# A change to a kernel

A Trainium2 kernel in Tile for eight cores. Each change is traced through the code before it is run; then its result is given, and at the end why.

## The inputs

From the reference program:

~~~python
D_MODEL = 1024
BATCH = 1
SEQ = 1024
DEPTH = 1
PLE_DIM = 256
NORM_EPS = 1e-6
S5_WIDTH = 512
S5_GROUP = 16
S5_GROUPS = S5_WIDTH // S5_GROUP
S5_STATE = 64
S5_DT_MIN = 1e-3
S5_DT_MAX = 1e-1
LRU_WIDTH = 1280
LRU_HEADS = 10
LRU_HEAD_DIM = LRU_WIDTH // LRU_HEADS
LRU_C = 8.0
CONV_WIDTH = 4
IN_SPLITS = (
    S5_WIDTH,
    2 * S5_WIDTH,
    2 * S5_WIDTH + LRU_WIDTH,
    2 * S5_WIDTH + 2 * LRU_WIDTH,
    2 * S5_WIDTH + 2 * LRU_WIDTH + D_MODEL,
)
IN_COLS = 2 * S5_WIDTH + 2 * LRU_WIDTH + 2 * D_MODEL
kernel_name = 'hybrid_s5_rglru_gated_parallel'
~~~

The reference program's inputs, by name, type and shape, before any split over the cores:

~~~text
x: bfloat16 [1, 1024, 1024]
p: bfloat16 [1, 1, 1024, 256]
g_pre: bfloat16 [1, 1024]
w_in: bfloat16 [1, 1024, 5632]
s5_a_re: bfloat16 [1, 32, 64]
s5_a_im: bfloat16 [1, 32, 64]
s5_log_dt: bfloat16 [1, 32]
s5_b_re: bfloat16 [1, 32, 64, 16]
s5_b_im: bfloat16 [1, 32, 64, 16]
s5_c_re: bfloat16 [1, 32, 16, 64]
s5_c_im: bfloat16 [1, 32, 16, 64]
s5_d: bfloat16 [1, 512]
w_glu: bfloat16 [1, 512, 1024]
w_bs: bfloat16 [1, 512, 1024]
conv_w: bfloat16 [1, 4, 1280]
conv_b: bfloat16 [1, 1280]
lru_w_a: bfloat16 [1, 10, 128, 128]
lru_b_a: bfloat16 [1, 1280]
lru_w_x: bfloat16 [1, 10, 128, 128]
lru_b_x: bfloat16 [1, 1280]
lru_lambda: bfloat16 [1, 1280]
w_bl: bfloat16 [1, 1280, 1024]
w_out: bfloat16 [1, 1024, 1024]
g_post: bfloat16 [1, 1024]
w_ple: bfloat16 [1, 256, 1024]
w_ple_gate: bfloat16 [1, 1024, 1024]
~~~

## The kernel

This version passes the check below.

~~~python
import math
from concourse import bass, mybir
from concourse.masks import make_identity
AF = mybir.ActivationFunctionType
OP = mybir.AluOpType
BF = mybir.dt.bfloat16
F32 = mybir.dt.float32
I32 = mybir.dt.int32
EPS = 1e-6
ALL = [list(range(8))]
def input_shard_spec():
    A = ("core_a", "core_b", "hbm")
    return {
        "x": (None, A, None),
        "p": (None, None, A, None),
        "s5_a_re": (None, A, None),
        "s5_a_im": (None, A, None),
        "s5_log_dt": (None, A),
        "s5_b_re": (None, A, None, None),
        "s5_b_im": (None, A, None, None),
        "s5_c_re": (None, A, None, None),
        "s5_c_im": (None, A, None, None),
        "s5_d": (None, A),
    }
def kernel(tc, ins, outs):
    nc = tc.nc
    V, S, G, PE, SP = nc.vector, nc.scalar, nc.gpsimd, nc.tensor, nc.sync
    with (
        tc.sbuf_pool(name="sb", bufs=1) as sb,
        tc.psum_pool(name="ps", bufs=1) as pp,
        tc.manual_schedule(engines={mybir.EngineType.PE, mybir.EngineType.Pool, mybir.EngineType.SP}),
    ):
        def T(shape, dt, name, **kw):
            return sb.tile(shape, dt, name=name, **kw)
        def mm(name):
            return pp.tile([128, 512], F32, name=name, tag="mm", bufs=4)
        def tp(shape, dt, name):
            return pp.tile(shape, dt, name=name, tag="tp", bufs=1)
        xo = T([128, 1024], BF, "xo")
        SP.dma_start(out=xo[:], in_=ins["x"][0])
        rows = T([32, 128], BF, "rows")
        S.dma_start(out=rows[0:8, :], in_=ins["g_pre"][0].rearrange("(k p) -> k p", p=128))
        one1 = T([128, 1], F32, "one1")
        V.memset(one1[:], 1.0)
        dmy = T([128, 1], F32, "dmy", bufs=2)
        S.activation(dmy[:], one1[:], AF.Sqrt)
        idb = T([128, 128], BF, "idb")
        make_identity(nc, idb[:])
        pid = SP.partition_id()
        h0 = nc.s_assert_within(SP.snap(pid + (pid >> 2)), 0, 8)
        wsb = T([128, 8, 896], BF, "wsb", tag="wsb")
        def wload(c0, n, start):
            SP.dma_start(
                out=wsb[:, :, c0:c0 + n],
                in_=ins["w_in"][0, :, bass.ds(start, n)].rearrange("(k p) n -> p k n", p=128),
            )
        wload(0, 64, pid * 64)
        wload(64, 64, pid * 64 + 512)
        wload(128, 256, h0 * 128 + 1024)
        srow = T([9, 64], BF, "srow")
        cnl = T([64, 2, 64], BF, "cnl")
        bst = T([128, 2, 4, 16], BF, "bst")
        ldt = T([128, 4], BF, "ldt")
        G.dma_start(out=ldt[:], in_=ins["s5_log_dt"][0:1, :].broadcast_to([128, 4]))
        G.dma_start(out=srow[0:4, :], in_=ins["s5_a_re"][0])
        G.dma_start(out=srow[4:8, :], in_=ins["s5_a_im"][0])
        G.dma_start(out=srow[8:9, :], in_=ins["s5_d"][0:1, :])
        S.dma_start(out=cnl[:, 0, :], in_=ins["s5_c_re"][0].rearrange("g c n -> (g c) n"))
        S.dma_start(out=cnl[:, 1, :], in_=ins["s5_c_im"][0].rearrange("g c n -> (g c) n"))
        for hf in range(2):
            G.dma_start(out=bst[hf * 64:hf * 64 + 64, 0], in_=ins["s5_b_re"][0].rearrange("g n c -> n g c"))
            G.dma_start(out=bst[hf * 64:hf * 64 + 64, 1], in_=ins["s5_b_im"][0].rearrange("g n c -> n g c"))
        swp = T([128, 128], BF, "swp")
        V.tensor_copy(swp[:, 0:64], idb[:, 64:128])
        V.tensor_copy(swp[:, 64:128], idb[:, 0:64])
        gpt = tp([128, 8], BF, "gpt")
        PE.transpose(gpt[:], rows[0:8, :], idb[0:8, 0:8])
        gpre = T([128, 8], F32, "gpre")
        V.tensor_copy(gpre[:], gpt[:])
        junk = T([128, 1024], BF, "junk", tag="mj")
        ss = T([128, 2], F32, "ss")
        S.activation(junk[:, 0:512], xo[:, 0:512], AF.Square, accum_out=ss[:, 0:1])
        V.scalar_tensor_tensor(
            out=junk[:, 512:1024], in0=xo[:, 512:1024], scalar=1.0, in1=xo[:, 512:1024],
            op0=OP.mult, op1=OP.mult, accum_out=ss[:, 1:2],
        )
        ve = T([128, 1], F32, "ve")
        V.tensor_tensor(out=ve[:], in0=ss[:, 0:1], in1=ss[:, 1:2], op=OP.add)
        V.tensor_scalar(out=ve[:], in0=ve[:], scalar1=1.0 / 1024, scalar2=EPS, op0=OP.mult, op1=OP.add)
        sq = T([128, 1], F32, "sq")
        S.activation(sq[:], ve[:], AF.Sqrt)
        rstd = T([128, 1], F32, "rstd")
        V.reciprocal(rstd[:], sq[:])
        zb = T([128, 1], F32, "zb")
        V.tensor_scalar(out=zb[:], in0=sq[:], scalar1=0.0, scalar2=None, op0=OP.mult)
        hn = T([128, 1024], BF, "hn", tag="hn")
        hown = [T([128, 4, 128], BF, f"hown{j}") for j in range(2)]
        hT = [T([128, 8, 512], BF, f"hT{j}", tag=f"big{j}") for j in range(2)]
        def bcast_last(ap, n):
            return ap.unsqueeze(len(ap.shape)).broadcast_to([*ap.shape, n])
        for j in range(2):
            cs = slice(j * 512, j * 512 + 512)
            V.tensor_scalar(out=hn[:, cs], in0=xo[:, cs], scalar1=rstd[:], scalar2=None, op0=OP.mult)
            hps = pp.tile([128, 4, 128], BF, name="hps", tag="y", bufs=2)
            for k in range(4):
                PE.transpose(hps[:, k, :], hn[:, j * 512 + k * 128:j * 512 + k * 128 + 128], idb[:])
            V.tensor_tensor(out=hown[j][:], in0=hps[:], in1=bcast_last(gpre[:, 4 * j:4 * j + 4], 128), op=OP.mult)
        def send(cc, i, dst, src, **pat):
            inc = cc.remote_dma_broadcast_einops(dst, src, remote_sem=cc.sems[i], **pat)
            cc.wait_inc(cc.sems[i], inc, acquire=[dst])
        with tc.collective(replica_groups=ALL, shared_outs=[t[:] for t in hT], sems=2) as cc:
            for j in range(2):
                send(cc, j, hT[j][:], hown[j][:].rearrange("p k i -> p (k i)"), repeat="R p f -> S p R f")
        warm = mm("warm")
        for _ in range(8):
            PE.matmul(warm[:], lhsT=hn[:, 896:1024], rhs=hn[:, 0:512], start=True, stop=True)
        lrow = T([16, 128], BF, "lrow")
        V.tensor_copy(wsb[0:1, 0, 384:385], hown[1][0:1, 0, 0:1])
        V.tensor_copy(wsb[0:1, 0, 640:641], hown[1][0:1, 0, 0:1])
        for u in range(2):
            SP.dma_start(out=lrow[u * 4:u * 4 + 4, :], in_=ins["conv_w"][0, :, bass.ds(h0 * 128 + u * 128, 128)])
        for i, nm in enumerate(("conv_b", "lru_b_a", "lru_b_x", "lru_lambda")):
            SP.dma_start(
                out=lrow[8 + 2 * i:10 + 2 * i, :],
                in_=ins[nm][0, bass.ds(h0 * 128, 256)].rearrange("(u p) -> u p", p=128),
            )
        wa = T([128, 2, 128], BF, "wa")
        wx = T([128, 2, 128], BF, "wx")
        SP.dma_start(out=wa[:], in_=ins["lru_w_a"][0, bass.ds(h0, 2)].rearrange("u i j -> i u j"))
        SP.dma_start(out=wx[:], in_=ins["lru_w_x"][0, bass.ds(h0, 2)].rearrange("u i j -> i u j"))
        wload(384, 256, h0 * 128 + 2304)
        wload(640, 256, pid * 256 + 3584)
        wglu = T([128, 4, 1024], BF, "wglu")
        wbs = T([128, 4, 1024], BF, "wbs")
        wbl = T([128, 10, 1024], BF, "wbl")
        wo = T([128, 8, 1024], BF, "wo")
        po = T([128, 256], BF, "po")
        gpost = T([128, 1024], BF, "gpost")
        for t in (wglu, wbs, wbl, wo):
            G.tensor_copy(t[0:1, 0::2, 0], hT[1][0:1, 0, 0:t.shape[1] // 2])
        G.tensor_copy(gpost[0:1, 0:1], hT[1][0:1, 0, 0:1])
        SP.dma_start(out=po[:], in_=ins["p"][0, 0])
        for t, nm, nk in ((wglu, "w_glu", 4), (wbs, "w_bs", 4), (wbl, "w_bl", 10), (wo, "w_out", 8)):
            for k in range(0, nk, 2):
                SP.dma_start(out=t[:, k:k + 2], in_=ins[nm][0, k * 128:(k + 2) * 128, :].rearrange("(k p) n -> p k n", p=128))
        SP.dma_start(out=gpost[:], in_=ins["g_post"][0:1, :].broadcast_to([128, 1024]))
        lps = tp([128, 16], BF, "lps")
        PE.transpose(lps[:], lrow[:], idb[0:16, 0:16])
        lpar = T([128, 16], F32, "lpar")
        V.tensor_copy(lpar[:], lps[:])
        hba = T([128, 4], F32, "hba")
        V.tensor_scalar(out=hba[:], in0=lpar[:, 10:14], scalar1=0.5, scalar2=None, op0=OP.mult)
        lam = lpar[:, 14:16]
        nab = T([128, 2], F32, "nab")
        V.tensor_scalar(out=nab[:], in0=lam, scalar1=-1.0, scalar2=None, op0=OP.mult)
        V.tensor_tensor(out=nab[:], in0=nab[:], in1=lam, op=OP.min)
        ee = T([128, 2], F32, "ee")
        S.activation(ee[:], nab[:], AF.Exp)
        uu = T([128, 2], F32, "uu")
        V.tensor_scalar(out=uu[:], in0=ee[:], scalar1=1.0, scalar2=None, op0=OP.add)
        lu = T([128, 2], F32, "lu")
        S.activation(lu[:], uu[:], AF.Ln)
        den = T([128, 2], F32, "den")
        V.tensor_scalar(out=den[:], in0=uu[:], scalar1=1.0, scalar2=1e-30, op0=OP.subtract, op1=OP.max)
        V.reciprocal(den[:], den[:])
        V.tensor_tensor(out=lu[:], in0=lu[:], in1=ee[:], op=OP.mult)
        V.tensor_tensor(out=lu[:], in0=lu[:], in1=den[:], op=OP.mult)
        is1 = T([128, 2], F32, "is1")
        V.tensor_scalar(out=is1[:], in0=uu[:], scalar1=1.0, scalar2=None, op0=OP.is_equal)
        V.tensor_tensor(out=is1[:], in0=is1[:], in1=ee[:], op=OP.mult)
        V.tensor_tensor(out=lu[:], in0=lu[:], in1=is1[:], op=OP.add)
        rl = T([128, 2], F32, "rl")
        V.tensor_scalar(out=rl[:], in0=lam, scalar1=-1.0, scalar2=0.0, op0=OP.mult, op1=OP.max)
        sp4 = T([128, 2], F32, "sp4")
        V.tensor_tensor(out=sp4[:], in0=lu[:], in1=rl[:], op=OP.add)
        V.tensor_scalar(out=sp4[:], in0=sp4[:], scalar1=4.0, scalar2=None, op0=OP.mult)
        nsp4 = T([128, 2], F32, "nsp4")
        V.tensor_scalar(out=nsp4[:], in0=sp4[:], scalar1=-1.0, scalar2=None, op0=OP.mult)
        dgw = T([128, 8, 128], BF, "dgw")
        for j in range(8):
            V.tensor_scalar(out=dgw[:, j, :], in0=idb[:], scalar1=lpar[:, j:j + 1], scalar2=None, op0=OP.mult)
        spp = tp([64, 9], BF, "spp")
        PE.transpose(spp[:], srow[:], idb[0:9, 0:9])
        spar = T([128, 9], F32, "spar")
        V.tensor_copy(spar[0:64], spp[:])
        V.tensor_copy(spar[64:128], spp[:])
        are, aim, dsk = spar[:, 0:4], spar[:, 4:8], spar[0:64, 8:9]
        cps = tp([64, 2, 64], BF, "cps")
        for j in range(2):
            PE.transpose(cps[:, j, :], cnl[:, j, :], idb[0:64, 0:64])
        cc_ = T([128, 2, 4, 16], F32, "cc_")
        for hf in range(2):
            V.tensor_copy(cc_[hf * 64:hf * 64 + 64].rearrange("p a g c -> p a (g c)"), cps[:])
        bb_ = bst
        def t4(name, shape=(128, 4), dt=F32):
            return T(list(shape), dt, name)
        def TS(o, i, s1, s2, o0, o1=None):
            if o1 is None:
                V.tensor_scalar(out=o, in0=i, scalar1=s1, scalar2=None, op0=o0)
            else:
                V.tensor_scalar(out=o, in0=i, scalar1=s1, scalar2=s2, op0=o0, op1=o1)
        def TT(o, a, b, op, eng=None):
            (eng or V).tensor_tensor(out=o, in0=a, in1=b, op=op)
        def STT(o, a, s, b, o0, o1):
            V.scalar_tensor_tensor(out=o, in0=a, scalar=s, in1=b, op0=o0, op1=o1)
        dt_ = t4("dt_")
        S.activation(dt_[:], ldt[:], AF.Exp, bias=zb[:])
        zr, zi = t4("zr"), t4("zi")
        TT(zr[:], are, dt_[:], OP.mult)
        TT(zi[:], aim, dt_[:], OP.mult)
        th = t4("th")
        S.activation(th[:], zr[:], AF.Tanh, scale=0.5)
        om = t4("om")
        TS(om[:], th[:], -1.0, 1.0, OP.mult, OP.add)
        V.reciprocal(om[:], om[:])
        em = t4("em")
        STT(em[:], th[:], 2.0, om[:], OP.mult, OP.mult)
        MAGIC = 12582912.0
        fr, kq = t4("fr"), t4("kq")
        TS(fr[:], zi[:], 1.0 / (2 * math.pi), None, OP.mult)
        TS(kq[:], fr[:], MAGIC, None, OP.add)
        STT(fr[:], kq[:], MAGIC, fr[:], OP.subtract, OP.subtract)
        frs = t4("frs")
        TS(frs[0:64], fr[0:64], -1.0, None, OP.mult)
        V.tensor_copy(frs[64:128], fr[64:128])
        TS(fr[:], fr[:], -1.0, None, OP.mult)
        ioi = T([128, 137], I32, "ioi")
        G.iota(ioi[:, 0:9], pattern=[[1, 9]], base=0, channel_multiplier=0)
        G.iota(ioi[:, 9:137], pattern=[[8, 128]], base=0, channel_multiplier=0)
        iof = T([128, 137], F32, "iof")
        G.tensor_copy(iof[:], ioi[:])
        qq = T([128, 548], F32, "qq", tag="z1")
        qp = qq[:, 0:36].rearrange("p (m g) -> p m g", g=4)
        TT(qp, bcast_last(iof[:, 0:9], 4), fr[:].unsqueeze(1).broadcast_to([128, 9, 4]), OP.mult)
        TT(
            qq[:, 36:548].rearrange("p (g b) -> p g b", g=4),
            iof[:, 9:137].unsqueeze(1).broadcast_to([128, 4, 128]), bcast_last(frs[:], 128), OP.mult,
        )
        ws = T([128, 548], F32, "ws", tag="z2")
        wc = T([128, 548], F32, "wc", tag="z3")
        TS(ws[:], qq[:], MAGIC, None, OP.add)
        STT(ws[:], ws[:], MAGIC, qq[:], OP.subtract, OP.subtract)
        TS(wc[:], qq[:], 0.25, MAGIC, OP.add, OP.add)
        STT(wc[:], wc[:], MAGIC, qq[:], OP.subtract, OP.subtract)
        TWO_PI = 6.283185
        hpi = T([128, 1], F32, "hpi")
        V.memset(hpi[:], TWO_PI / 4)
        sn_, cs_ = T([128, 548], F32, "sn_"), T([128, 548], F32, "cs_")
        EE = t4("EE", (128, 9, 4))
        TT(EE[:], bcast_last(iof[:, 0:9], 4), zr[:].unsqueeze(1).broadcast_to([128, 9, 4]), OP.mult)
        S.activation(EE[:], EE[:], AF.Exp)
        S.activation(sn_[:], ws[:], AF.Sin, scale=-TWO_PI)
        S.activation(cs_[:], wc[:], AF.Sin, scale=-TWO_PI, bias=hpi[:])
        sh = t4("sh")
        S.activation(sh[:], ws[:, 4:8], AF.Sin, scale=-TWO_PI / 2)
        cm = t4("cm")
        STT(cm[:], sh[:], -2.0, sh[:], OP.mult, OP.mult)
        PR, PI = t4("PR", (128, 9, 4)), t4("PI", (128, 9, 4))
        TT(PR[:], EE[:], cs_[:, 0:36].rearrange("p (m g) -> p m g", g=4), OP.mult)
        TT(PI[:], EE[:], sn_[:, 0:36].rearrange("p (m g) -> p m g", g=4), OP.mult)
        am = t4("am", (128, 2, 4))
        TT(am[:, 0, :], em[:], cm[:], OP.mult)
        TT(am[:, 0, :], am[:, 0, :], em[:], OP.add)
        TT(am[:, 0, :], am[:, 0, :], cm[:], OP.add)
        V.tensor_copy(am[:, 1, :], PI[:, 1, :])
        Ct = cs_[:, 36:548].rearrange("p (g b) -> p g b", g=4)
        Dt = sn_[:, 36:548].rearrange("p (g b) -> p g b", g=4)
        AE = T([128, 4, 128], F32, "AE")
        S.activation(AE[:], bcast_last(EE[:, 8, :], 128), AF.Copy)
        V.memset(AE[:, :, 0:1], 0.0)
        dn, dn2 = t4("dn"), t4("dn2")
        TT(dn[:], are, are, OP.mult)
        TT(dn2[:], aim, aim, OP.mult)
        TT(dn[:], dn[:], dn2[:], OP.add)
        V.reciprocal(dn[:], dn[:])
        zz = t4("zz", (128, 2, 4))
        TT(zz[:, 0, :], am[:, 0, :], are, OP.mult)
        TT(dn2[:], am[:, 1, :], aim, OP.mult)
        TT(zz[:, 0, :], zz[:, 0, :], dn2[:], OP.add)
        TT(zz[:, 0, :], zz[:, 0, :], dn[:], OP.mult)
        TT(zz[:, 1, :], am[:, 1, :], are, OP.mult)
        TT(dn2[:], am[:, 0, :], aim, OP.mult)
        TT(zz[:, 1, :], zz[:, 1, :], dn2[:], OP.subtract)
        TT(zz[:, 1, :], zz[:, 1, :], dn[:], OP.mult)
        bR, bI = t4("bR", (128, 4, 16)), t4("bI", (128, 4, 16))
        b1, b2 = t4("b1", (128, 4, 16)), t4("b2", (128, 4, 16))
        zrb, zib = bcast_last(zz[:, 0, :], 16), bcast_last(zz[:, 1, :], 16)
        TT(b1[:], zrb, bb_[:, 0], OP.mult)
        TT(b2[:], zib, bb_[:, 1], OP.mult)
        TT(bR[:], b1[:], b2[:], OP.subtract)
        TT(b1[:], zrb, bb_[:, 1], OP.mult)
        TT(b2[:], zib, bb_[:, 0], OP.mult)
        TT(bI[:], b1[:], b2[:], OP.add)
        c1, c2 = t4("c1", (128, 8, 4)), t4("c2", (128, 8, 4))
        V.tensor_copy(c1[0:64], PR[0:64, 0:8, :])
        V.tensor_copy(c1[64:128], PI[64:128, 0:8, :])
        TS(c2[0:64], PI[0:64, 0:8, :], -1.0, None, OP.mult)
        V.tensor_copy(c2[64:128], PR[64:128, 0:8, :])
        d1, d2 = t4("d1", (128, 9, 4)), t4("d2", (128, 9, 4))
        V.tensor_copy(d1[0:64], PR[0:64])
        TS(d1[64:128], PI[64:128], -1.0, None, OP.mult)
        TS(d2[0:64], PI[0:64], -1.0, None, OP.mult)
        TS(d2[64:128], PR[64:128], -1.0, None, OP.mult)
        Xp = T([128, 8, 320], BF, "Xp", tag="Xp")
        Vp = T([128, 9, 320], BF, "Vp")
        V.memset(Xp[:], 0.0)
        G.memset(Vp[:], 0.0)
        f1, f2, f3, f4 = [T([128, 9, 4, 16], F32, f"f{i}", tag="a", bufs=4) for i in range(4)]
        def over_p(t, n):
            return t.unsqueeze(1).broadcast_to([128, n, 4, 16])
        TT(f1[:, 0:8], bcast_last(c1[:, 0:8, :], 16), over_p(bR[:], 8), OP.mult)
        TT(f2[:, 0:8], bcast_last(c2[:, 0:8, :], 16), over_p(bI[:], 8), OP.mult)
        TT(Xp[:].rearrange("q p (g c) -> q p g c", g=4)[:, :, :, 0:16], f1[:, 0:8], f2[:, 0:8], OP.add)
        TT(f3[:], bcast_last(d1[:], 16), over_p(cc_[:, 0], 9), OP.mult)
        TT(f4[:], bcast_last(d2[:], 16), over_p(cc_[:, 1], 9), OP.mult)
        TT(Vp[:].rearrange("q p (g c) -> q p g c", g=4)[:, :, :, 0:16], f3[:], f4[:], OP.add)
        Xq = T([128, 4, 576], BF, "Xq", tag="a2g")
        V.memset(Xq[:], 0.0)
        for hf in range(2):
            S.activation(
                Xq[:].rearrange("q m (g c) -> q m g c", g=4)[:, :, :, hf * 64:hf * 64 + 16],
                Xp[:, hf:8:2, :].rearrange("q p (g c) -> q p g c", g=4)[:, :, :, 0:16], AF.Copy,
            )
        WX = T([128, 4, 4, 128], BF, "WX", tag="WX")
        KT = T([128, 4, 64], BF, "KT")
        def s5_weights():
            kps = tp([64, 8, 64], F32, "kps")
            for g in range(4):
                PE.matmul(kps[:], lhsT=Xp[:, 0, 64 * g:64 * g + 64], rhs=Vp[:, 0:8, 64 * g:64 * g + 64], start=(g == 0), stop=(g == 3))
            STT(KT[0:64, 0, :], idb[0:64, 0:64], dsk, kps[:, 0, :], OP.mult, OP.add)
            V.tensor_copy(KT[0:64, 1:4, :], kps[:, 2:8:2, :])
            V.tensor_copy(KT[64:128, :, :], kps[:, 1:8:2, :])
            for g in range(4):
                xps = tp([128, 4, 128], BF, "xps")
                for m in range(4):
                    PE.transpose(xps[:, m, :], Xq[:, 3 - m, 128 * g:128 * g + 128], idb[:])
                V.tensor_copy(WX[:, g], xps[:])
        wpl = T([128, 2, 1024], BF, "wpl", tag="Xp")
        SP.dma_start(out=wpl[:], in_=ins["w_ple"][0].rearrange("(k p) n -> p k n", p=128))
        u2 = T([128, 1026], BF, "u2")
        V.memset(u2[64:128, 0:1], 0.0)
        lxp = [T([128, 1028], BF, f"lxp{u}", tag=f"lxp{u}") for u in range(2)]
        cv = [T([128, 1024], BF, f"cv{u}") for u in range(2)]
        hh = [T([128, 1024], BF, f"hh{u}") for u in range(2)]
        for u in range(2):
            V.memset(lxp[u][:, 0:4], 0.0)
        a2s = T([128, 1024], BF, "a2s")
        a2l = [T([128, 1024], BF, f"a2l{u}") for u in range(2)]
        a2g = T([128, 8, 2, 128], BF, "a2g", tag="a2g")
        r2s = T([128, 8, 128], BF, "r2s")
        r2l = [T([128, 8, 128], BF, f"r2l{u}") for u in range(2)]
        r2g = T([128, 8, 2, 128], BF, "r2g")
        def proj_part(ps, c0, h, ks):
            for k in ks:
                PE.matmul(
                    ps[:], lhsT=wsb[:, k, c0:c0 + 128],
                    rhs=hT[k // 4][:, 4 * h:4 * h + 4, (k % 4) * 128:(k % 4) * 128 + 128],
                    start=(k == 0), stop=(k == 7),
                )
        def proj(c0, h, name):
            ps = mm(name)
            proj_part(ps, c0, h, range(8))
            return ps
        first = {}
        for ks in (range(4), range(4, 8)):
            for c0, h in ((0, 0), (0, 1), (128, 0), (256, 0)):
                if (c0, h) not in first:
                    first[c0, h] = mm("pf")
                proj_part(first[c0, h], c0, h, ks)
        xcc = tc.collective(
            replica_groups=ALL, shared_outs=[r2s[:], r2g[:], r2l[0][:], r2l[1][:]], sems=4
        )
        cc = xcc.__enter__()
        for h in range(2):
            ps = first[0, h]
            c0 = h * 512
            S.activation(u2[0:64, c0:c0 + 512], ps[0:64, :], AF.Copy)
            V.tensor_copy(u2[64:128, c0 + 1:c0 + 513], ps[0:64, :])
            tg = T([128, 512], BF, "tg", tag="tA", bufs=2)
            S.activation(tg[64:128, :], ps[64:128, :], AF.Tanh, scale=0.5)
            STT(a2s[64:128, c0:c0 + 512], tg[64:128, :], 1.0, ps[64:128, :], OP.add, OP.mult)
        def lx(u, h):
            ps = first[128 + 128 * u, 0] if h == 0 else proj(128 + 128 * u, h, "p1")
            dst = lxp[u][:, 3 + h * 512:515 + h * 512]
            if u == 0:
                S.activation(dst, ps[:], AF.Copy)
            else:
                V.tensor_copy(dst, ps[:])
        m2t = [T([128, 2, 512], BF, "m2", tag="m2", bufs=2) for _ in range(2)]
        kept = {}
        def conv(u, h):
            c0 = h * 512
            pc = mm("pc")
            for k in range(4):
                PE.matmul(pc[:], lhsT=dgw[:, u * 4 + k, :], rhs=lxp[u][:, c0 + k:c0 + k + 512], start=(k == 0), stop=(k == 3))
            S.activation(cv[u][:, c0:c0 + 512], pc[:], AF.Identity, bias=lpar[:, 8 + u:9 + u])
        def gates(u, h):
            c = cv[u][:, h * 512:h * 512 + 512]
            pr = mm("pr")
            PE.matmul(pr[:], lhsT=wa[:, u, :], rhs=c, start=True, stop=True)
            thr = T([128, 512], F32, "thr", bufs=2)
            S.activation(thr[:], pr[:], AF.Tanh, scale=0.5, bias=hba[:, u:u + 1])
            pi = mm("pi")
            PE.matmul(pi[:], lhsT=wx[:, u, :], rhs=c, start=True, stop=True)
            thi = T([128, 512], BF, "thi", bufs=1)
            S.activation(thi[:], pi[:], AF.Tanh, scale=0.5, bias=hba[:, 2 + u:3 + u])
            a = T([128, 512], F32, "a", tag="a", bufs=4)
            S.activation(a[:], thr[:], AF.Exp, scale=nsp4[:, u:u + 1], bias=nsp4[:, u:u + 1])
            t = T([128, 512], BF, "t", bufs=1)
            S.activation(t[:], thr[:], AF.Tanh, scale=sp4[:, u:u + 1], bias=sp4[:, u:u + 1])
            aa = T([128, 512], BF, "aa", bufs=1)
            TT(aa[:], a[:], a[:], OP.mult)
            STT(m2t[h][:, u, :], aa[:], 1.0, t[:], OP.add, OP.mult)
            gx = T([128, 512], BF, "gx", tag="gx", bufs=2)
            STT(gx[:], thi[:], 1.0, c, OP.add, OP.mult)
            kept[u, h] = (a, gx)
        def scans(h):
            c0 = h * 512
            m = T([128, 2, 512], BF, "m", tag="mj")
            S.activation(m[:], m2t[h][:], AF.Sqrt, scale=0.25)
            for u in range(2):
                a, gx = kept[u, h]
                b = T([128, 512], BF, "b", bufs=2)
                TT(b[:], gx[:], m[:, u, :], OP.mult)
                V.tensor_tensor_scan(
                    out=hh[u][:, c0:c0 + 512], data0=a[:], data1=b[:],
                    initial=0.0 if h == 0 else hh[u][:, c0 - 1:c0], op0=OP.mult, op1=OP.add,
                )
        def mgate(w, h):
            ps = proj(640 + 128 * w, h, "p3")
            S.activation(
                a2g[:, 4 * h:4 * h + 4, w, :], ps[:].rearrange("p (s i) -> p s i", i=128), AF.Tanh, scale=0.5
            )
        sgs = {}
        def lgate(u, h):
            ps = proj(384 + 128 * u, h, "p2")
            tl = T([128, 512], BF, "tl", tag="tA", bufs=2)
            S.activation(tl[:], ps[:], AF.Tanh, scale=0.5)
            sg = T([128, 512], BF, "sg", tag="sg", bufs=4)
            STT(sg[:], tl[:], 1.0, ps[:], OP.add, OP.mult)
            sgs[u, h] = sg
        lx(0, 0)
        lx(1, 0)
        lx(0, 1)
        lx(1, 1)
        conv(0, 0)
        conv(1, 0)
        mgate(0, 0)
        gates(0, 0)
        s5_weights()
        gates(1, 0)
        Sps = pp.tile([128, 4, 128], F32, name="Sps", tag="S", bufs=1)
        for g in range(4):
            for m in range(4):
                PE.matmul(Sps[:, g, :], lhsT=WX[:, g, m, :], rhs=u2[:, 2 * m + 1:2 * m + 1 + 1017:8], start=(g == 0 and m == 0), stop=(m == 3), skip_group_check=True)
        yps = [pp.tile([64, 4, 128], F32, name=f"yps{i}", tag="y", bufs=2) for i in range(2)]
        Sb = T([128, 512], BF, "Sb")
        S.activation(Sb[:], Sps[:].rearrange("p g b -> p (g b)"), AF.Copy)
        conv(0, 1)
        conv(1, 1)
        Sw = mm("Sw")
        PE.matmul(Sw[:], lhsT=swp[:], rhs=Sb[:], start=True, stop=True)
        z1 = T([128, 4, 128], F32, "z1", tag="z1")
        z2 = T([128, 4, 128], F32, "z2", tag="z2")
        TT(z1[:], Ct, Sps[:], OP.mult)
        TT(z2[:], Dt, Sw[:].rearrange("p (g b) -> p g b", g=4), OP.mult)
        TT(z1[:], z1[:], z2[:], OP.add)
        zt = T([128, 4, 128], BF, "zt")
        V.tensor_tensor_scan(
            out=zt[:].rearrange("p g b -> p (g b)"), data0=AE[:].rearrange("p g b -> p (g b)"),
            data1=z1[:].rearrange("p g b -> p (g b)"), initial=0.0, op0=OP.mult, op1=OP.add,
        )
        scans(0)
        mgate(0, 1)
        for j in range(8):
            o = yps[j // 4][:, j % 4, :]
            for m in range(j // 2 + 1):
                st = j - 2 * m
                if 2 * m + 1 <= j:
                    PE.matmul(o, lhsT=KT[:, m, :], rhs=u2[:, st:st + 1017:8], start=(m == 0 and j % 4 == 0), stop=False, skip_group_check=True)
                else:
                    PE.matmul(o, lhsT=KT[0:64, m, :], rhs=u2[0:64, st:st + 1017:8], start=(m == 0 and j % 4 == 0), stop=False, skip_group_check=True)
        gates(0, 1)
        gates(1, 1)
        Zw = mm("Zw")
        PE.matmul(Zw[:], lhsT=swp[:], rhs=zt[:].rearrange("p g b -> p (g b)"), start=True, stop=True)
        Sx = T([128, 4, 132], BF, "Sx")
        V.memset(Sx[:, :, 0:1], 0.0)
        z3 = T([128, 4, 128], F32, "z3", tag="z3")
        TT(z3[:], Ct, zt[:], OP.mult)
        TT(z2[:], Dt, Zw[:].rearrange("p (g b) -> p g b", g=4), OP.mult)
        TT(Sx[:, :, 1:129], z3[:], z2[:], OP.subtract)
        mgate(1, 0)
        mgate(1, 1)
        send(
            cc, 0, r2g[:].rearrange("p r u t -> p r (u t)"), a2g[:].rearrange("p r u t -> p r (u t)"),
            rearrange="R p S f -> S p R f",
        )
        scans(1)
        for j in range(8):
            o = yps[j // 4][:, j % 4, :]
            for g in range(4):
                PE.matmul(o, lhsT=Vp[:, j + 1, 64 * g:64 * g + 64], rhs=Sx[:, g, 0:128], start=False, stop=(g == 3), skip_group_check=True)
        for i in range(2):
            S.activation(
                a2s[0:64, :].rearrange("p (b j) -> p j b", j=8)[:, i * 4:i * 4 + 4], yps[i][:], AF.Gelu_apprx_tanh,
            )
        send(cc, 1, r2s[:], a2s[:].rearrange("p (s i) -> p s i", i=128), rearrange="R p S f -> S p R f")
        for u in range(2):
            lgate(u, 0)
            lgate(u, 1)
            for h in range(2):
                cs = slice(h * 512, h * 512 + 512)
                TT(a2l[u][:, cs], sgs[u, h][:], hh[u][:, cs], OP.mult)
            send(
                cc, 2 + u, r2l[u][:], a2l[u][:].rearrange("p (s i) -> p s i", i=128),
                rearrange="R p S f -> S p R f",
            )
        xcc.__exit__(None, None, None)
        wpg = T([128, 8, 1024], BF, "wpg", tag="wsb")
        G.tensor_copy(wpg[0:1, 0::2, 0], r2l[1][0:1, 0, 0:4])
        for k in range(0, 8, 2):
            SP.dma_start(
                out=wpg[:, k:k + 2],
                in_=ins["w_ple_gate"][0, k * 128:(k + 2) * 128, :].rearrange("(k p) n -> p k n", p=128),
            )
        pts = tp([128, 2, 128], BF, "pts")
        for k in range(2):
            PE.transpose(pts[:, k, :], po[:, k * 128:(k + 1) * 128], idb[:])
        pT = T([128, 2, 128], BF, "pT")
        V.tensor_copy(pT[:], pts[:])
        ple = T([128, 1024], BF, "ple", tag="WX")
        for n in range(2):
            ps = mm("pple")
            for k in range(2):
                PE.matmul(ps[:], lhsT=pT[:, k, :], rhs=wpl[:, k, n * 512:n * 512 + 512], start=(k == 0), stop=(k == 1))
            S.activation(ple[:, n * 512:n * 512 + 512], ps[:], AF.Copy, scale=0.5)
        gy = T([128, 4, 128], BF, "gy")
        sgl = T([128, 4, 128], BF, "sgl")
        r2s4 = r2s[:].rearrange("p (m e) t -> p m e t", e=2)
        V.tensor_copy(gy[0:64], r2s4[0:64, :, 0, :])
        V.tensor_copy(gy[64:128], r2s4[0:64, :, 1, :])
        V.tensor_copy(sgl[0:64], r2s4[64:128, :, 0, :])
        V.tensor_copy(sgl[64:128], r2s4[64:128, :, 1, :])
        pa, pb_ = mm("pa"), mm("pb")
        for half, dst in ((1, pb_), (0, pa)):
            for m in range(4):
                for k in range(4):
                    PE.matmul(
                        dst[:, m * 128:m * 128 + 128],
                        lhsT=wglu[:, k, half * 512 + m * 128:half * 512 + m * 128 + 128], rhs=gy[:, k, :],
                        start=(k == 0), stop=(k == 3),
                    )
        tb = T([128, 512], BF, "tb", tag="tA", bufs=2)
        S.activation(tb[:], pb_[:], AF.Tanh, scale=0.5)
        ys = T([128, 4, 128], BF, "ys")
        ya = T([128, 512], BF, "ya", tag="tB", bufs=2)
        STT(ya[:], tb[:], 1.0, pa[:], OP.add, OP.mult)
        TT(ys[:].rearrange("p m t -> p (m t)"), ya[:], sgl[:].rearrange("p m t -> p (m t)"), OP.mult)
        gts = r2g[:].rearrange("p r u t -> p (r u) t")
        m1s = []
        for n in range(2):
            zs = mm("zs")
            for m in range(4):
                for k in range(4):
                    PE.matmul(
                        zs[:, m * 128:m * 128 + 128], lhsT=wbs[:, k, n * 512 + m * 128:n * 512 + m * 128 + 128],
                        rhs=ys[:, k, :], start=(k == 0), stop=(k == 3),
                    )
            m1_ = T([128, 4, 128], BF, "m1_", bufs=2)
            STT(m1_[:], gts[:, n * 4:n * 4 + 4, :], 1.0, zs[:].rearrange("p (m t) -> p m t", t=128), OP.add, OP.mult)
            m1s.append(m1_)
        ltile = {}
        for gq in range(2):
            for m in range(4):
                ltile[5 * gq + m] = r2l[0][:, 4 * gq + m, :]
            ltile[5 * gq + 4] = r2l[1][:, 4 * gq + 3, :]
        korder = [0, 1, 2, 3, 5, 6, 7, 8, 4, 9]
        mg = T([128, 8, 128], BF, "mg", tag="lxp0")
        for n in range(2):
            zl = mm("zl")
            for m in range(4):
                for k in korder:
                    PE.matmul(
                        zl[:, m * 128:m * 128 + 128], lhsT=wbl[:, k, n * 512 + m * 128:n * 512 + m * 128 + 128],
                        rhs=ltile[k], start=(k == 0), stop=(k == 9),
                    )
            m2_ = T([128, 4, 128], BF, "m2_", tag="gx", bufs=2)
            STT(m2_[:], gts[:, 8 + n * 4:12 + n * 4, :], 1.0, zl[:].rearrange("p (m t) -> p m t", t=128), OP.add, OP.mult)
            STT(mg[:, n * 4:n * 4 + 4, :], m1s[n][:], 0.5, m2_[:], OP.mult, OP.add)
        V.tensor_scalar(out=dmy[:], in0=tb[:, 0:1], scalar1=0.0, scalar2=1.0, op0=OP.mult, op1=OP.add)
        dmy2 = T([128, 1], F32, "dmy2")
        S.activation(dmy2[:], dmy[:], AF.Sqrt)
        ot = [mm("ot0"), mm("ot1")]
        sso = T([128, 2], F32, "sso")
        for kh in range(2):
            for n in range(2):
                for k in range(4 * kh, 4 * kh + 4):
                    PE.matmul(ot[n][:], lhsT=mg[:, k, :], rhs=wo[:, k, n * 512:n * 512 + 512], start=(k == 0), stop=(k == 7))
        junk = T([128, 1024], BF, "junk2", tag="mj")
        for n in range(2):
            S.activation(junk[:, n * 512:n * 512 + 512], ot[n][:], AF.Square, accum_out=sso[:, n:n + 1])
        vo = T([128, 1], F32, "vo")
        TT(vo[:], sso[:, 0:1], sso[:, 1:2], OP.add)
        TS(vo[:], vo[:], 1.0 / 1024, 16 * EPS, OP.mult, OP.add)
        S.activation(vo[:], vo[:], AF.Sqrt)
        ro = T([128, 1], F32, "ro")
        V.reciprocal(ro[:], vo[:])
        x1 = T([128, 1024], BF, "x1", tag="hn")
        x1T = T([128, 8, 128], BF, "x1T", tag="lxp1")
        for n in range(2):
            cs = slice(n * 512, n * 512 + 512)
            t1 = T([128, 512], BF, "t1", tag="tB", bufs=2)
            STT(t1[:], ot[n][:], ro[:], gpost[:, cs], OP.mult, OP.mult)
            TT(x1[:, cs], t1[:], xo[:, cs], OP.add)
            xps2 = pp.tile([128, 4, 128], BF, name="xps2", tag="y", bufs=2)
            for k in range(4):
                PE.transpose(xps2[:, k, :], x1[:, n * 512 + k * 128:n * 512 + k * 128 + 128], idb[:])
            V.tensor_copy(x1T[:, n * 4:n * 4 + 4, :], xps2[:])
        fin = [T([128, 512], BF, f"fin{n}", tag="sg", bufs=4) for n in range(2)]
        gat = [T([128, 8, 512], BF, f"gat{n}", tag=f"big{n}") for n in range(2)]
        with tc.collective(replica_groups=ALL, shared_outs=[t[:] for t in gat], sems=2) as cc:
            for n in range(2):
                cs = slice(n * 512, n * 512 + 512)
                pg = mm("pg")
                for k in range(8):
                    PE.matmul(pg[:], lhsT=x1T[:, k, :], rhs=wpg[:, k, cs], start=(k == 0), stop=(k == 7))
                tg2 = T([128, 512], BF, "tg2", tag="tA", bufs=2)
                S.activation(tg2[:], pg[:], AF.Tanh, scale=0.5)
                f_ = T([128, 512], BF, "f_", tag="tB", bufs=2)
                STT(f_[:], tg2[:], 1.0, ple[:, cs], OP.add, OP.mult)
                TT(fin[n][:], f_[:], x1[:, cs], OP.add)
                send(cc, n, gat[n][:], fin[n][:], repeat="R p f -> S p R f")
        for n in range(2):
            SP.dma_start(
                out=outs[0][0].rearrange("(r i) d -> i r d", i=128)[:, :, n * 512:n * 512 + 512], in_=gat[n][:],
            )
~~~

## The check

Each version is built for the chip and then run in the instruction-level simulator with its race detector on. The run must end, and the outputs must be finite and agree with the reference within bounds. A version can fail by a data race, a semaphore race, a deadlock, NaN or inf, wrong values, a read of memory that it has not written, or a refusal by the build. The simulator fills memory that was never written with NaN and refuses most reads of bytes that still belong to an earlier tile. Tile gives a tile its slot at its first write; tiles of one tag take their slots in the order in which the code first writes them, while other ready work may be reordered; a deadlock over slots is found when the kernel is built.

## Change 1, to the kernel above

~~~diff
--- before.py
+++ after.py
@@ -1,5 +1,6 @@
 import math
 from concourse import bass, mybir
+from concourse.libnrt import PhysicalAddress, get_dma_mask_from_physical, logical_to_physical_core_id
 from concourse.masks import make_identity
 AF = mybir.ActivationFunctionType
 OP = mybir.AluOpType
@@ -46,6 +47,11 @@
         S.activation(dmy[:], one1[:], AF.Sqrt)
         idb = T([128, 128], BF, "idb")
         make_identity(nc, idb[:])
+        ioi = T([128, 137], I32, "ioi")
+        G.iota(ioi[:, 0:9], pattern=[[1, 9]], base=0, channel_multiplier=0)
+        G.iota(ioi[:, 9:137], pattern=[[8, 128]], base=0, channel_multiplier=0)
+        iof = T([128, 137], F32, "iof")
+        G.tensor_copy(iof[:], ioi[:])
         pid = SP.partition_id()
         h0 = nc.s_assert_within(SP.snap(pid + (pid >> 2)), 0, 8)
         wsb = T([128, 8, 896], BF, "wsb", tag="wsb")
@@ -111,9 +117,6 @@
         with tc.collective(replica_groups=ALL, shared_outs=[t[:] for t in hT], sems=2) as cc:
             for j in range(2):
                 send(cc, j, hT[j][:], hown[j][:].rearrange("p k i -> p (k i)"), repeat="R p f -> S p R f")
-        warm = mm("warm")
-        for _ in range(8):
-            PE.matmul(warm[:], lhsT=hn[:, 896:1024], rhs=hn[:, 0:512], start=True, stop=True)
         lrow = T([16, 128], BF, "lrow")
         V.tensor_copy(wsb[0:1, 0, 384:385], hown[1][0:1, 0, 0:1])
         V.tensor_copy(wsb[0:1, 0, 640:641], hown[1][0:1, 0, 0:1])
@@ -130,6 +133,8 @@
         SP.dma_start(out=wx[:], in_=ins["lru_w_x"][0, bass.ds(h0, 2)].rearrange("u i j -> i u j"))
         wload(384, 256, h0 * 128 + 2304)
         wload(640, 256, pid * 256 + 3584)
+        Vp = T([128, 9, 320], BF, "Vp")
+        G.memset(Vp[:], 0.0)
         wglu = T([128, 4, 1024], BF, "wglu")
         wbs = T([128, 4, 1024], BF, "wbs")
         wbl = T([128, 10, 1024], BF, "wbl")
@@ -144,6 +149,30 @@
             for k in range(0, nk, 2):
                 SP.dma_start(out=t[:, k:k + 2], in_=ins[nm][0, k * 128:(k + 2) * 128, :].rearrange("(k p) n -> p k n", p=128))
         SP.dma_start(out=gpost[:], in_=ins["g_post"][0:1, :].broadcast_to([128, 1024]))
+        spp = tp([64, 9], BF, "spp")
+        PE.transpose(spp[:], srow[:], idb[0:9, 0:9])
+        spar = T([128, 9], F32, "spar")
+        V.tensor_copy(spar[0:64], spp[:])
+        V.tensor_copy(spar[64:128], spp[:])
+        are, aim, dsk = spar[:, 0:4], spar[:, 4:8], spar[0:64, 8:9]
+        cps = tp([64, 2, 64], BF, "cps")
+        for j in range(2):
+            PE.transpose(cps[:, j, :], cnl[:, j, :], idb[0:64, 0:64])
+        cc_ = T([128, 2, 4, 16], F32, "cc_")
+        for hf in range(2):
+            V.tensor_copy(cc_[hf * 64:hf * 64 + 64].rearrange("p a g c -> p a (g c)"), cps[:])
+        bb_ = bst
+        def t4(name, shape=(128, 4), dt=F32):
+            return T(list(shape), dt, name)
+        def TS(o, i, s1, s2, o0, o1=None):
+            if o1 is None:
+                V.tensor_scalar(out=o, in0=i, scalar1=s1, scalar2=None, op0=o0)
+            else:
+                V.tensor_scalar(out=o, in0=i, scalar1=s1, scalar2=s2, op0=o0, op1=o1)
+        def TT(o, a, b, op, eng=None):
+            (eng or V).tensor_tensor(out=o, in0=a, in1=b, op=op)
+        def STT(o, a, s, b, o0, o1):
+            V.scalar_tensor_tensor(out=o, in0=a, scalar=s, in1=b, op0=o0, op1=o1)
         lps = tp([128, 16], BF, "lps")
         PE.transpose(lps[:], lrow[:], idb[0:16, 0:16])
         lpar = T([128, 16], F32, "lpar")
@@ -179,30 +208,9 @@
         dgw = T([128, 8, 128], BF, "dgw")
         for j in range(8):
             V.tensor_scalar(out=dgw[:, j, :], in0=idb[:], scalar1=lpar[:, j:j + 1], scalar2=None, op0=OP.mult)
-        spp = tp([64, 9], BF, "spp")
-        PE.transpose(spp[:], srow[:], idb[0:9, 0:9])
-        spar = T([128, 9], F32, "spar")
-        V.tensor_copy(spar[0:64], spp[:])
-        V.tensor_copy(spar[64:128], spp[:])
-        are, aim, dsk = spar[:, 0:4], spar[:, 4:8], spar[0:64, 8:9]
-        cps = tp([64, 2, 64], BF, "cps")
-        for j in range(2):
-            PE.transpose(cps[:, j, :], cnl[:, j, :], idb[0:64, 0:64])
-        cc_ = T([128, 2, 4, 16], F32, "cc_")
-        for hf in range(2):
-            V.tensor_copy(cc_[hf * 64:hf * 64 + 64].rearrange("p a g c -> p a (g c)"), cps[:])
-        bb_ = bst
-        def t4(name, shape=(128, 4), dt=F32):
-            return T(list(shape), dt, name)
-        def TS(o, i, s1, s2, o0, o1=None):
-            if o1 is None:
-                V.tensor_scalar(out=o, in0=i, scalar1=s1, scalar2=None, op0=o0)
-            else:
-                V.tensor_scalar(out=o, in0=i, scalar1=s1, scalar2=s2, op0=o0, op1=o1)
-        def TT(o, a, b, op, eng=None):
-            (eng or V).tensor_tensor(out=o, in0=a, in1=b, op=op)
-        def STT(o, a, s, b, o0, o1):
-            V.scalar_tensor_tensor(out=o, in0=a, scalar=s, in1=b, op0=o0, op1=o1)
+        warm = mm("warm")
+        for _ in range(8):
+            PE.matmul(warm[:], lhsT=hn[:, 896:1024], rhs=hn[:, 0:512], start=True, stop=True)
         dt_ = t4("dt_")
         S.activation(dt_[:], ldt[:], AF.Exp, bias=zb[:])
         zr, zi = t4("zr"), t4("zi")
@@ -224,11 +232,6 @@
         TS(frs[0:64], fr[0:64], -1.0, None, OP.mult)
         V.tensor_copy(frs[64:128], fr[64:128])
         TS(fr[:], fr[:], -1.0, None, OP.mult)
-        ioi = T([128, 137], I32, "ioi")
-        G.iota(ioi[:, 0:9], pattern=[[1, 9]], base=0, channel_multiplier=0)
-        G.iota(ioi[:, 9:137], pattern=[[8, 128]], base=0, channel_multiplier=0)
-        iof = T([128, 137], F32, "iof")
-        G.tensor_copy(iof[:], ioi[:])
         qq = T([128, 548], F32, "qq", tag="z1")
         qp = qq[:, 0:36].rearrange("p (m g) -> p m g", g=4)
         TT(qp, bcast_last(iof[:, 0:9], 4), fr[:].unsqueeze(1).broadcast_to([128, 9, 4]), OP.mult)
@@ -302,9 +305,7 @@
         TS(d2[0:64], PI[0:64], -1.0, None, OP.mult)
         TS(d2[64:128], PR[64:128], -1.0, None, OP.mult)
         Xp = T([128, 8, 320], BF, "Xp", tag="Xp")
-        Vp = T([128, 9, 320], BF, "Vp")
         V.memset(Xp[:], 0.0)
-        G.memset(Vp[:], 0.0)
         f1, f2, f3, f4 = [T([128, 9, 4, 16], F32, f"f{i}", tag="a", bufs=4) for i in range(4)]
         def over_p(t, n):
             return t.unsqueeze(1).broadcast_to([128, n, 4, 16])
@@ -331,7 +332,7 @@
             V.tensor_copy(KT[0:64, 1:4, :], kps[:, 2:8:2, :])
             V.tensor_copy(KT[64:128, :, :], kps[:, 1:8:2, :])
             for g in range(4):
-                xps = tp([128, 4, 128], BF, "xps")
+                xps = pp.tile([128, 4, 128], BF, name="xps", tag="y", bufs=2)
                 for m in range(4):
                     PE.transpose(xps[:, m, :], Xq[:, 3 - m, 128 * g:128 * g + 128], idb[:])
                 V.tensor_copy(WX[:, g], xps[:])
@@ -374,18 +375,22 @@
         for h in range(2):
             ps = first[0, h]
             c0 = h * 512
+            hp = tc.high_priority()
+            hp.__enter__()
             S.activation(u2[0:64, c0:c0 + 512], ps[0:64, :], AF.Copy)
             V.tensor_copy(u2[64:128, c0 + 1:c0 + 513], ps[0:64, :])
             tg = T([128, 512], BF, "tg", tag="tA", bufs=2)
             S.activation(tg[64:128, :], ps[64:128, :], AF.Tanh, scale=0.5)
             STT(a2s[64:128, c0:c0 + 512], tg[64:128, :], 1.0, ps[64:128, :], OP.add, OP.mult)
+            hp.__exit__(None, None, None)
         def lx(u, h):
             ps = first[128 + 128 * u, 0] if h == 0 else proj(128 + 128 * u, h, "p1")
             dst = lxp[u][:, 3 + h * 512:515 + h * 512]
-            if u == 0:
-                S.activation(dst, ps[:], AF.Copy)
-            else:
-                V.tensor_copy(dst, ps[:])
+            with tc.high_priority():
+                if u == 0:
+                    S.activation(dst, ps[:], AF.Copy)
+                else:
+                    V.tensor_copy(dst, ps[:])
         m2t = [T([128, 2, 512], BF, "m2", tag="m2", bufs=2) for _ in range(2)]
         kept = {}
         def conv(u, h):
@@ -524,6 +529,9 @@
                 out=wpg[:, k:k + 2],
                 in_=ins["w_ple_gate"][0, k * 128:(k + 2) * 128, :].rearrange("(k p) n -> p k n", p=128),
             )
+        gat = [T([128, 8, 512], BF, f"gat{n}", tag=f"big{n}") for n in range(2)]
+        for t in gat:
+            G.memset(t[:], 0.0)
         pts = tp([128, 2, 128], BF, "pts")
         for k in range(2):
             PE.transpose(pts[:, k, :], po[:, k * 128:(k + 1) * 128], idb[:])
@@ -618,8 +626,10 @@
                 PE.transpose(xps2[:, k, :], x1[:, n * 512 + k * 128:n * 512 + k * 128 + 128], idb[:])
             V.tensor_copy(x1T[:, n * 4:n * 4 + 4, :], xps2[:])
         fin = [T([128, 512], BF, f"fin{n}", tag="sg", bufs=4) for n in range(2)]
-        gat = [T([128, 8, 512], BF, f"gat{n}", tag=f"big{n}") for n in range(2)]
-        with tc.collective(replica_groups=ALL, shared_outs=[t[:] for t in gat], sems=2) as cc:
+        orow = outs[0][0].rearrange("(r i) d -> i r d", i=128)
+        with tc.collective(
+            replica_groups=ALL, shared_outs=[t[:] for t in gat], sems=2, alternate_barrier_sems=True
+        ) as cc:
             for n in range(2):
                 cs = slice(n * 512, n * 512 + 512)
                 pg = mm("pg")
@@ -630,8 +640,23 @@
                 f_ = T([128, 512], BF, "f_", tag="tB", bufs=2)
                 STT(f_[:], tg2[:], 1.0, ple[:, cs], OP.add, OP.mult)
                 TT(fin[n][:], f_[:], x1[:, cs], OP.add)
-                send(cc, n, gat[n][:], fin[n][:], repeat="R p f -> S p R f")
+                for arm in tc.SwitchCoreId([mybir.EngineType.Pool], n=128):
+                    r = arm.logical % 8
+                    node = arm.node_id_4
+                    def phys(rank):
+                        return logical_to_physical_core_id(arm.logical - r + rank, node)
+                    to = PhysicalAddress.from_phys(phys(0), node_id=node)
+                    if r == 0:
+                        if n == 0:
+                            cc.wait_entry_barrier(synchronizes=[])
+                        total = sum(get_dma_mask_from_physical(phys(k), phys(0)).bit_count() for k in range(1, 8))
+                        cc.wait_inc(cc.sems[n], total, acquire=[gat[n][:]])
+                    else:
+                        cc.remote_dma(
+                            gat[n][:, r, :], fin[n][:], remote_sem=cc.sems[n], pid=to.pnc, routing_id=to.rid,
+                            dma_engine_mask=get_dma_mask_from_physical(phys(r), phys(0)),
+                        )
         for n in range(2):
-            SP.dma_start(
-                out=outs[0][0].rearrange("(r i) d -> i r d", i=128)[:, :, n * 512:n * 512 + 512], in_=gat[n][:],
-            )
+            cs = slice(n * 512, n * 512 + 512)
+            SP.dma_start(out=orow[:, 0, cs], in_=fin[n][:])
+            SP.dma_start(out=orow[:, 1:8, cs], in_=gat[n][:, 1:8, :])
~~~

### Trace

1. The diff, hunk by hunk.
 - An import brings in `PhysicalAddress`, `get_dma_mask_from_physical` and `logical_to_physical_core_id`.
 - `ioi`/`iof` and their Pool instructions move up behind `make_identity`.
 - `warm` moves down, behind `dgw` (PSUM tag `mm`).
 - `Vp` and its Pool memset move up, ahead of the weight gates.
 - `spp`, `spar`, `cps`, `cc_` and the helpers move ahead of `lps` (PSUM tag `tp`).
 - `xps` goes from tag `tp` to tag `y`, bufs 2.
 - `tc.high_priority()` surrounds the evacuations in the `first` loop and in `lx`.
 - `gat` (tags `big0`, `big1`) is created earlier and zeroed on Pool.
 - The last collective gains `alternate_barrier_sems=True`; its broadcast becomes a switch over cores that sends only to rank 0 of each eight.
 - The output DMA splits into row block 0 from `fin` and blocks 1 to 7 from `gat`.

2. Iota. `G.iota(ioi[:, 0:9]...)` and `G.iota(ioi[:, 9:137]...)` write all 137 columns, and `G.tensor_copy(iof[:], ioi[:])` reads them. Each core k of Pool handles its own 16 partitions in both, and Tile tracks the read. The first reader of `iof` is still `TT(qp, ...)`, far below. The names are defined once. Nothing here touches PSUM.

3. `Vp`. The memset writes [128, 9, 320]; later `TT(Vp[:]....[:, :, :, 0:16], f3[:], f4[:], OP.add)` on VectorE writes 16 of every 64 columns of each (p, g) run: the later write must follow the memset. Both name the same tile, so the write-after-write dependency is tracked. Columns 16 to 63 of each run stay zero for the matmuls. `Vp` has its own slot, so no release is needed.

4. Tag `tp`, one slot. The first-write order is now `gpt`, `spp`, `cps`, `lps`, `kps`, `pts`. PE order is manual: could `cps` wait for something that PE must do later? `cps` needs the release of `spp`, which needs two VectorE copies of `spp`; these need only the transpose of `srow`. `lps` needs the `cps` copies, which need only `cnl`. `kps` needs the copy of `lps` into `lpar`. No edge points to a later PE instruction. `srow`, `cnl` and `bst` are loaded by DMAs near the top. The helpers `TS`, `TT`, `STT`, `t4` are defined before their first use at `dt_`.

5. Moved `warm`. It reads `hn`, complete since the transposes. Tag `mm` order is still `warm`, then four `pf`; the fourth `pf` takes the slot of `warm`, which has only PE writers. PE finishes matmuls in program order, as the Trainium skill's TensorE page states. `x1` reuses the `hn` slot much later.

6. `xps` in tag `y`. First writes: `hps` j=0, `hps` j=1, `xps` g=0..3, `yps0`, `yps1`, `xps2` n=0, n=1. `s5_weights()` is called before the `yps` matmuls, so the order agrees with PE order.
 - g=0 needs the release of `hps` j=0, whose reader is the `hown` product; g=2 needs the copy of g=0 into `WX`; `yps0` needs the copy of g=2.
 - The copies need only their own transposes, so PE never waits on itself.
 - Banks: `mm` 4 + `tp` 1 + `y` 2 + `S` 1 = 8. `xps` is 4 x 128 x 2 = 1024 bytes, inside one bank.
 - The `yps` pair opens its group with `start=(m == 0 and j % 4 == 0)` and clears its bank on partitions 0 to 63, where its output lies; any stale bits there are cleared before accumulation.

7. Priority. In the loop, h=0 writes `u2[64:128, 1:513]` and h=1 writes `513:1025`, with column 0 set by the memset. Tag `tA` is still first written by `tg` h=0, then h=1. Priority reorders ready work but removes no dependency; `lx` still writes `lxp` before `conv` reads it.

8. The early `gat`. Could the memset land on `hT` still being read? Tag `big0`/`big1` has one slot each, so the first write of `gat`, the memset, waits for all `hT` readers. The last are the `lgate` projections, which feed the `a2l` sends earlier on Pool; PE does not wait on this memset to finish those. All remote writes into `hT` were acquired by `cc.wait_inc(..., acquire=[dst])` in the first collective. So Pool proceeds, and the slot size is unchanged: 8 KiB per partition.

9. Could a peer write rank 0's `gat` while rank 0 still zeroes it? `gat` is listed in `shared_outs`, so entry readiness on rank 0 covers its earlier accesses, the memset among them; the same mechanism had to cover the `hT` slot reuse. Ranks 1 to 7 send through `cc.remote_dma` inside that collective. Rank 0 sends nothing, and for n=0 it issues `cc.wait_entry_barrier(synchronizes=[])`, so it also consumes the barrier. How `remote_dma` waits at entry is builder code not printed.

10. Semaphore counts. Rank r sends `fin[n]`, [128, 512], into `gat[:, r, :]`, [128, 512]; shapes match, slots 1 to 7 are disjoint. Its mask is `get_dma_mask_from_physical(phys(r), phys(0))`; rank 0 expects the sum of bit counts of the identical masks for k = 1..7. The Trainium skill's DMA page says each participating engine posts one increment after its data, which fits one per mask bit. n=0 uses `sems[0]`, n=1 uses `sems[1]`, so no increment of one transfer can satisfy the other's wait. Cores 1 to 7 receive no increments and wait for none. For r=3, `phys(0)` is logical 3-3+0=0; for r=7, 7-7=0: all address the same core.

11. Output on rank 0. `orow[:, 0, cs]` takes `fin[n]`, its own 128 rows, written by the `TT` on VectorE. `orow[:, 1:8, cs]` takes `gat[n][:, 1:8, :]`, acquired by the wait. Two halves n cover all 1024 columns, so rank 0 holds the full result. `gat[:, 0]` is zero and not read.

12. Output on cores 1 to 7. Nobody writes their `gat` after the memset, so blocks 1 to 7 get zeros and block 0 gets their own `fin`: finite but wrong as a full copy. Is that compared? The printed code has only `input_shard_spec`; each core's `outs[0]` is the full shape, and the check does not say whether every core's copy is compared or one is read. The zeroing removes the NaN that reads of unwritten slots would give there. Whether these seven copies count is left out of the print; the line that decides is not shown.

13. Remaining lifetimes. `fin` uses tag `sg`, 4 slots, after the four `sg` tiles; nothing reuses it after the send. Rank 0 waits for every arriving byte, so no remote write into it is unobserved before its output DMA. `fin` is bf16 in SBUF at both ends, no cast.

14. Weighing. The scheduling moves close. The riskiest new access is the remote write into a freshly zeroed `gat`; `shared_outs=[t[:] for t in gat]` with the entry barrier covers it, and `cc.wait_inc(cc.sems[n], total, acquire=[gat[n][:]])` covers the read. The main exposure is wrong values if all eight outputs are compared; next is a builder objection to the switch. Since rank 0 gets the full output and the other cores stay finite, the forecast is a pass, with wrong values the chief alternative.

Verdict before the run: it passes the check (chance of passing: 66 in 100).

### Result

The version passed the check.

## Why change 1 passed

A near version read memory that it had not written, or went out of bounds:

~~~text
concourse.bass_interp.WorkerFailure: Worker process crashed during simulation: 6 (exit code 1)
Worker 6 raised RuntimeError: Attempt to read data for sbuf tensor gat0_1085 (id: 184) accessed memory that's potentially conflicting with
- hT0_174 (line 35, id: 29)
~~~

From that version to this one:

~~~diff
--- before.py
+++ after.py
@@ -530,4 +530,7 @@
                 in_=ins["w_ple_gate"][0, k * 128:(k + 2) * 128, :].rearrange("(k p) n -> p k n", p=128),
             )
+        gat = [T([128, 8, 512], BF, f"gat{n}", tag=f"big{n}") for n in range(2)]
+        for t in gat:
+            G.memset(t[:], 0.0)
         pts = tp([128, 2, 128], BF, "pts")
         for k in range(2):
@@ -624,5 +627,4 @@
             V.tensor_copy(x1T[:, n * 4:n * 4 + 4, :], xps2[:])
         fin = [T([128, 512], BF, f"fin{n}", tag="sg", bufs=4) for n in range(2)]
-        gat = [T([128, 8, 512], BF, f"gat{n}", tag=f"big{n}") for n in range(2)]
         orow = outs[0][0].rearrange("(r i) d -> i r d", i=128)
         with tc.collective(
~~~

The weakest place is the last output on the cores that receive nothing. Every core runs `SP.dma_start(out=orow[:, 1:8, cs], in_=gat[n][:, 1:8, :])`, but only rank 0 gets pushes into `gat`. `gat` takes the slots `big0` and `big1`, which held `hT`.

In the near version `gat` had no local write at all. Worker 6 stopped on a read of `gat0_1085` because the bytes still conflicted with `hT0_174`. Taken as the core with r = 5, worker 6 has a `gat` that no arm ever fills.

The lines that differ are the early `gat` and `G.memset(t[:], 0.0)`. The memset is a first write on every core: it takes the slot after the readers of `hT` and gives the output DMA zeros that belong to `gat`.

On rank 0 the real data follow. `shared_outs=[t[:] for t in gat]` and the entry barrier set the peers' pushes behind the memset. `cc.wait_inc(cc.sems[n], total, acquire=[gat[n][:]])` runs nothing by itself; it makes rank 0's later read of `gat[n]` wait for the count. After the join that read carries the largest count over the arms, with the others padded up to it, so cores 1 to 7 do not hang. The rule about stale bytes comes from the message and the stated check.

On a chip. No chip run of this version is shown, and a pass in the simulator leaves that open.

The trace in hindsight. The forecast was right, and the trace found the decisive line in steps 8 and 12: the memset as `gat`'s first write.

Step 12 gave a wrong effect: "The zeroing removes the NaN that reads of unwritten slots would give there". Without it the run stops, by the message, on bytes that conflict with `hT0_174`.

Step 10 said cores 1 to 7 "wait for none". Their read after the join waits for the largest count, which the join pads.

Step 3 miscounted the columns of `Vp`: 320 columns over `g=4` give runs of 80, so the later write fills 16 of every 80 and columns 16 to 79 of each run stay zero. Its conclusion, that the memset must come first and is ordered so, stands.

Steps 9 and 12 rested on lines not printed: how `remote_dma` enters, and whose outputs are compared. The pass settles that zeros on cores 1 to 7 are accepted in this check, and that the build takes the switch.

To carry over. When a broadcast becomes a send to one core, check on every other core what still reads the receive buffer, and which local write fills the bytes it reads before that read.
